# A change to a kernel

A Trainium2 kernel in Tile. Each change is traced through the code before it is run; then its result is given, and at the end why.

## The inputs

From the reference program:

~~~python
D_MODEL = 1024
BATCH = 1
SEQ = 512
DEPTH = 2
CTX_LEN = 256
GRID_W = 64
N_MOD = 6
RMS_EPS = 1e-6
NEG_INF = -1e30
D_POOL = D_MODEL // 2
POOL_WINDOWS = (2, 4, 8, 16)
D_POOL_GROUP = D_POOL // len(POOL_WINDOWS)
NA_HEAD_DIM = 64
D_NA = D_MODEL - D_POOL
NA_HEADS = D_NA // NA_HEAD_DIM
WIN_R = 8
WIN_C = 16
D_IN_EVEN = D_POOL + 3 * D_NA
RW_HEAD = 64
RW_HEADS = D_MODEL // RW_HEAD
DECAY_LORA = 64
AAA_LORA = 64
GATE_LORA = 128
GN_EPS = 64e-5
D_FF = 4 * D_MODEL
DEPTH_2 = 1
MLA_HEADS = 8
MLA_NOPE = 64
MLA_ROPE = 32
MLA_V = 64
MLA_Q_LORA = 512
MLA_KV_LORA = 256
DIL_HEADS = 8
DIL_HEAD_DIM = 64
DIL_PATTERNS = ((128, 1), (512, 4), (2048, 16))
DIL_WIDTH = DIL_HEADS * DIL_HEAD_DIM
MIX_WIDTH = MLA_HEADS * MLA_V + DIL_WIDTH
IN_COLS = MLA_Q_LORA + MLA_KV_LORA + MLA_ROPE + 3 * DIL_WIDTH
D_FF_2 = 2816
CONV_WIDTH = 3
ROPE_THETA = 10000.0
EPS = 1e-6
Q_BLOCK = 128
NEG_INF_2 = -1e30
_drawn_inputs = setup_inputs
def setup_inputs(seed=0):
    out = dict(first_inputs(seed))
    for name, value in second_inputs(seed + 1).items():
        if name != "x":
            out[name + "_2"] = value
    return out
def setup_inputs(seed=0):
    import zlib
    import numpy as np
    out = dict(_drawn_inputs(seed))
    spreads = {}
    factors = {'ev_rpb': 8.0,
     'rw_w1': 8.0,
     'rw_w2': 8.0,
     'rw_a0': 4.463,
     'rw_a1': 5.624,
     'rw_a2': 5.61,
     'rw_kk': 3.672,
     'rw_lnb': 8.0,
     'b_ada_2': 3.474,
     'g_mix_norm_2': 8.0,
     'g_q_lat_2': 8.0,
     'g_kv_lat_2': 8.0,
     'g_mla_q_nope_2': 8.0,
     'g_mla_q_pe_2': 8.0,
     'g_mla_k_nope_2': 8.0,
     'g_mla_k_pe_2': 8.0,
     'g_dil_q_2': 8.0,
     'g_dil_k_2': 8.0,
     'g_ffn_norm_2': 4.488,
     'b_conv_2': 8.0}
    for name, (base, spread) in spreads.items():
        noise = np.random.default_rng([zlib.crc32(name.encode()), seed]).standard_normal(out[name].shape)
        drawn = base * np.exp(spread * noise) if base else spread * noise
        out[name] = jnp.asarray(drawn.astype(out[name].dtype))
    for name, factor in factors.items():
        out[name] = (out[name] * factor).astype(out[name].dtype)
    return out
~~~

## The kernel

This version passes the check below. Parts that the changes do not touch are left out, as marked.

~~~python
import itertools
import math
from contextlib import ExitStack
import numpy as np
import concourse.bass as bass
import concourse.tile as tile
from concourse import mybir
F32 = mybir.dt.float32
F32R = mybir.dt.float32r
BF16 = mybir.dt.bfloat16
I32 = mybir.dt.int32
AF = mybir.ActivationFunctionType
ALU = mybir.AluOpType
AX = mybir.AxisListType
PSUM = bass.MemoryType.PSUM
DRAM = bass.MemoryType.DRAM
NX, NC_, D = 512, 256, 1024
NT = NX + NC_
NEG = -1e30
WSTART = (0, 8, 24, 32)
CH = 64
# ... lines 22 to 32 left out
def _cols_layout():
    names = [
        ("c", 8), ("cc", 8), ("c2", 8),
        ("adab0", 48), ("adab1", 48), ("adab2", 48),
        ("ng", 64), ("psc", 4), ("mu", 48),
        ("w0", 16), ("a0", 16), ("kk", 8), ("ka", 16), ("rk", 16), ("lng", 8), ("lnb", 8),
# ... lines 39 to 47 left out
CST = {}
def _consts():
    parts = {}
    p = np.arange(128)
    parts["ident"] = np.eye(128)
    parts["one"] = np.full((128, 1), 1.0)
# ... lines 54 to 56 left out
    parts["sel1"] = sel
    parts["sel64"] = sel / 64
    inve = np.zeros((4, 2, 8))
    for g, w in enumerate((2, 4, 8, 16)):
        tt = np.arange(64)
        cnt = np.clip(tt + w // 2, 0, 64) - np.clip(tt - w // 2, 0, 64)
        inve[g, 0], inve[g, 1] = 1.0 / cnt[:8], 1.0 / cnt[-8:]
    parts["inve"] = np.broadcast_to(inve.reshape(1, -1), (128, 64))
    q = p[:, None]
    x = np.arange(512)[None, :] - 384
    parts["mcaus"] = np.where(x <= q, 0.0, NEG)
    dist = q - x
    n = ((dist <= 128).astype(int) + (dist % 4 == 0) + (dist % 16 == 0)) * (dist >= 0)
    parts["mdil"] = np.where(n > 0, np.log(np.maximum(n, 1)), NEG)
    s = np.arange(64)
    strict = (s[:, None] < s[None, :]).astype(float)
    incl = (s[:, None] <= s[None, :]).astype(float)
# ... lines 74 to 80 stand in the diff
    parts["invf"] = np.broadcast_to(np.concatenate([d64, d32]), (128, 48))
    o = 0
    cols = []
    for k, v in parts.items():
        v = np.asarray(v, np.float32)
        CST[k] = (o, v.shape[1])
        o += v.shape[1]
        cols.append(v)
    return np.ascontiguousarray(np.concatenate(cols, 1))
CST_ARR = _consts()
def _na_index():
    idx = np.full((4, 128, 256), 15 * 31)
    for b in range(4):
        for r in range(8):
            for cl in range(16):
                c = 16 * b + cl
                cs = min(max(c - 8, 0), 48)
                for r2 in range(8):
                    for j in range(32):
                        c2 = WSTART[b] + j
                        if cs <= c2 < cs + 16:
                            idx[b, r * 16 + cl, r2 * 32 + j] = (r2 - r + 7) * 31 + (c2 - c + 15)
    return idx
def prep(inp):
# ... lines 105 to 107 left out
    a["cT"] = np.ascontiguousarray(g["ctx"][0].T.reshape(8, 128, NC_).transpose(1, 0, 2))
# ... lines 109 to 119 left out
    put("ng", _colv(g["norm_g"]))
# ... lines 121 to 124 left out
    put("w0", dj(g["rw_w0"][0]))
# ... lines 126 to 134 left out
    one = np.ones(64, np.float32)
# ... lines 136 to 142 left out
    a["cst"] = CST_ARR
# ... lines 144 to 156 left out
    for n in ("wr", "wk", "wv", "wo"):
        a[n] = _units(g["rw_" + n][0], 8, 256)
    lora = np.concatenate([g["rw_w1"][0, 0], g["rw_w1"][0, 1], g["rw_a1"][0, 0], g["rw_a1"][0, 1], g["rw_g1"][0]], 1)
    a["lora1"] = _units(lora, 8, 128)
# ... lines 161 to 181 left out
class Split:
    def __init__(self, pool, groups, tag="h", kb=8):
        self.t = {}
        for g, v, n, o in groups:
            self.t[g] = [pool.tile([128, kb, n], F32R, name=f"{tag}_{g}{p}", tag=f"{tag}_{g}{p}") for p in ("hi", "lo")]
    def tok(self, part, g):
        return self.t[g[0]][part][:, :, g[3] % NX:g[3] % NX + g[2]]
    def __call__(self, k, g):
        return [self.t[g[0]][p][:, k, g[3] % NX:g[3] % NX + g[2]] for p in (0, 1)]
class Scan:
    def __init__(self, prog):
        self.p, self.nc = prog, prog.nc
        nc = self.nc
        self.pools, self.side = [], {}
# ... lines 196 to 200 left out
        self.mreset = self.cp.tile([128, NT], BF16, name="mreset")
        nc.vector.memset(self.mreset, 1.0)
        nc.vector.memset(self.mreset[:, ::CH], 0.0)
        self.P = self.cp.tile([128, 2, NT // CH, 1 + CH], F32, name="P")
# ... lines 205 to 216 left out
    def pool(self, name, bufs, side="left"):
        q = self.p.tc.alloc_tile_pool(name=name, bufs=bufs, side=side)
        self.pools.append(q)
        self.side[q] = side
        return q
    def const(self, name):
        o, n = CST[name]
        t = self.cp.tile([128, n], F32, name="c_" + name)
        self.nc.sync.dma_start(t, self.p.i["cst"][:, o:o + n])
        return t
    def late(self):
        nc = self.nc
        self.p.psum_swap(("mm", "v"), b0=1, b1=1, y=2)
# ... lines 230 to 236 left out
    def interleave(self, work, steps, first=0):
        for k, i in enumerate(work):
            g = steps[first + k * (len(steps) - first) // len(work)]
# ... lines 240 to 246 left out
    def front(self, blk):
        nc = self.nc
        C0 = math.exp(-0.5)
        NP = NT // CH
        ident = self.p.cst("ident")
        rows = slice(blk * 128, (blk + 1) * 128)
# ... lines 253 to 259 left out
        def products(g, hd, Gs, bk):
# ... lines 261 to 263 left out
            for c0 in range(0, 4, nc_):
                cs = slice(c0, c0 + nc_)
# ... lines 266 to 268 left out
                for d in range(2):
                    o = dr[1 - d]
                    nc.vector.tensor_tensor(G[o, d, cs], ps[o, :, d, :], mask[o, 0:1].to_broadcast([64, nc_, CH]), ALU.mult)
                    a, us = d * 64, slice(hd * NP + p0 + c0, hd * NP + p0 + c0 + nc_)
                    nc.scalar.copy(Ld[a:a + 32, us, :], ps[a:a + 32, :, d, :])
                    nc.scalar.copy(Ld[a + 32:a + 64, us, 0:32], ps[a + 32:a + 64, :, d, 32:64])
                if g:
                    nc.vector.tensor_tensor(G[:, 6:8, cs].rearrange("p d c t -> p c d t"), ps[:, :, 2:4, :],
                                            mask[:, 1:2].unsqueeze(1).to_broadcast([128, nc_, 2, CH]), ALU.mult)
        def turn(g, Gs, bk):
            pt = self.p.pt("a")
            for c in range(4):
                nc.tensor.transpose(pt[:, c * 128:(c + 1) * 128], bk[g][:, c].rearrange("p a t -> p (a t)"), ident)
            b = 4 if g else 2
            nc.scalar.copy(Gs[g][:, b:b + 2].rearrange("p d c k -> p c d k"), pt.rearrange("p (c d k) -> p c d k", c=4, d=2))
        for hd in range(2):
# ... lines 285 to 291 left out
            cs = fp.tile([128, NT], F32, name="cs", tag="cs")
# ... lines 293 to 335 left out
    def rest(self, z=None):
# ... lines 337 to 339 left out
        rows = slice(blk * 128, (blk + 1) * 128)
# ... lines 341 to 396 left out
        def new_zu(p):
            t = self.zp.tile([128, 2, 2, 2, 64], F32, name="ZU", tag=f"ZU{blk % 2}")
            if p < NP:
                for d in range(2):
                    r = slice(64, 128) if d == 0 else slice(0, 64)
                    src = self.p.vt[d, p * CH:(p + 1) * CH, rows]
# ... lines 403 to 426 left out
                        nc.tensor.matmul(z3[dr[d], hd, :], self.p.cst("ident")[:, dr[d]], zu[:, d, 0, hd, :], start=True, stop=False)
# ... lines 428 to 445 left out
        for tt in range(4):
# ... lines 447 to 464 left out
class Prog:
# ... lines 466 to 468 left out
        self.side = None
    def tap(self, name, ap):
        if self.dbg is not None and name in self.dbg:
# ... lines 472 to 475 left out
    def cst(self, name):
        o, n = CST[name]
        return self.cstt[:, o:o + n]
    def pt(self, tag, shape=(128, 512)):
        return self.psp[tag].tile(list(shape), F32, name=tag, tag=tag)
    def wload(self, src, n, queue=None):
        raw = self.wrp.tile([128, 2048], F32, name="wr", tag="wr")
        (queue or self.nc.sync).dma_start(raw[:, :n], src)
        return raw
    def wsplit(self, src, n=2048, eng=None):
        nc = self.nc
        raw = self.wload(src, n)
        hi = self.wsp.tile([128, 2048], F32R, name="wh", tag="wh")
        lo = self.wsp.tile([128, 2048], F32R, name="wl", tag="wl")
        nc.scalar.copy(hi[:, :n], raw[:, :n])
        (eng or nc.vector).tensor_tensor(lo[:, :n], raw[:, :n], hi[:, :n], ALU.subtract)
        return hi, lo
    def mm3(self, out, lhs, rhs, first=True, last=True):
        mm = self.nc.tensor.matmul
        mm(out, lhs[0], rhs[0], start=first, stop=False)
        mm(out, lhs[0], rhs[1], start=False, stop=False)
        return mm(out, lhs[1], rhs[0], start=False, stop=last)
    def split_sb(self, hi, lo, src):
        self.nc.scalar.copy(hi, src)
        self.nc.vector.tensor_tensor(lo, src, hi, ALU.subtract)
# ... lines 501 to 510 left out
        for _ in range(1 if sqrt else 3):
# ... lines 512 to 522 left out
        for tt in range(nt):
            nc.tensor.matmul(bc[:, tt * 128:(tt + 1) * 128], rb[:, tt, :], self.cst("ident"), start=True, stop=True)
# ... lines 525 to 534 left out
        ps = self.pt(f"s{g}")
# ... lines 536 to 539 left out
                nc.tensor.matmul(ps[:, :256], self.cst("one").to_broadcast([128, 128]), sq, start=i == 0, stop=i == len(blocks) - 1)
# ... lines 541 to 554 left out
        for tt in range(2):
            nc.tensor.transpose(ps[:, 256 + tt * 128:384 + tt * 128], acc[:, tt * 128:(tt + 1) * 128], self.cst("ident"))
# ... lines 557 to 560 left out
        return self.bcast(r, 256, ps, rb=self.gt(g).rearrange("p (t k) -> p t k", t=2))
    def modulate(self, blocks, g, bc, acol, scol, hi, lo, f32=None):
# ... lines 563 to 580 left out
    def ada_vec(self, wname, bname, vecs, cgs, mod):
# ... lines 582 to 584 left out
        for cg in cgs:
            acc = [self.adap.tile([128, 256], F32, name=f"acc{v}", tag=f"acc{v}", bufs=self.ada_bufs) for v in range(nv)]
            for kq in range(4):
                raw = self.adap.tile([128, 2, 256], F32, name="adaw", tag="adaw", bufs=2)
# ... lines 589 to 614 left out
    def ada_pool(self, bufs):
        self.ada_bufs = bufs
        self.adap = self.tc.alloc_tile_pool(name=self.uniq("adap"), bufs=2, side="right")
# ... lines 618 to 620 left out
        ps = self.pt(self.adatag)
        for v in range(nv):
            for m in range(2):
                nc.tensor.transpose(ps[:, (m * nv + v) * 128:(m * nv + v + 1) * 128], acc[v][:, m * 128:(m + 1) * 128], self.cst("ident"))
# ... lines 625 to 641 left out
    def ada_first(self, act, mod):
# ... lines 643 to 648 left out
        for cg in range(8):
            if cg == 3:
                self.load_x()
            raws.append(room[cg] if cg < 6 else self.wrp.tile([128, 2048], F32, name="wr", tag="wr"))
# ... lines 653 to 655 left out
        for cg in range(8):
            raw = raws[cg]
# ... lines 658 to 673 left out
    def run(self):
        tc, nc = self.tc, self.nc
        with ExitStack() as ctx:
            E = ctx.enter_context
            self.const = E(tc.tile_pool(name="const", bufs=1))
            self.small = E(tc.tile_pool(name="small", bufs=3))
# ... lines 680 to 683 left out
            self.dram = E(tc.tile_pool(name="dram", bufs=1, space=DRAM))
# ... lines 685 to 687 left out
            self.cstt = c.tile([128, n], F32, name="cst")
# ... lines 689 to 713 left out
    def wpools(self, ctx, nr=2, ns=2):
        self.wrp = ctx.enter_context(self.tc.tile_pool(name="wrp", bufs=nr))
        if ns:
            self.wsp = ctx.enter_context(self.tc.tile_pool(name="wsp", bufs=ns))
    def vecs01(self):
        return self.silu[:, 0:2, :].rearrange("p v k -> p k v")
    def groups(self):
# ... lines 721 to 723 left out
    def stream(self, g):
        _, v, n, o = g
# ... lines 726 to 742 left out
    def layer0(self):
        tc, nc = self.tc, self.nc
        with ExitStack() as ctx:
            E = ctx.enter_context
# ... lines 747 to 754 left out
            groups = self.groups()
# ... lines 756 to 783 left out
    def proj_mid(self, layer, wname, cat, y, act, groups):
# ... lines 785 to 787 left out
        def products():
            for u, g in [(u, g) for u in range(2) for g in groups] + self.pair_order(2, fine):
                _, v, n, o = g
# ... lines 791 to 801 left out
    def mid(self, layer, done, y, act, groups):
# ... lines 803 to 814 left out
        for g in done or fine:
            _, v, n, o = g
# ... lines 817 to 825 left out
    def mlp(self, layer, h, y, groups):
# ... lines 827 to 832 left out
        with ExitStack() as ctx:
# ... lines 834 to 836 left out
            for j in range(8):
                fs = [[hp.tile([128, 2, nt], F32R, name=f) for f in ("fh", "fl")] for u in range(2)]
                w = {}
                for u, g in self.pair_order(0, fine) if j == 0 else [(u, g) for u in range(2) for g in groups]:
                    _, v, n, o = g
# ... lines 842 to 860 left out
                for u, g in self.pair_order(0, fine) if j == 7 else [(u, g) for u in range(2) for g in groups]:
                    _, v, n, o = g
# ... lines 863 to 883 left out
    def even_mixer(self, act, ap, kv, h):
        tc, nc = self.tc, self.nc
        vd = self.dram.tile([NX, 512], F32, name="v_rows")
# ... lines 887 to 890 left out
        groups = self.groups()
        def cols(ps, w, m, g):
            _, v, n, o = g
# ... lines 894 to 898 left out
        for u, g in self.pair_order(4, self.halves(groups)):
            _, v, n, o = g
# ... lines 901 to 910 left out
        self.side = self.ada_vec("ada0", "adab0", self.vecs01(), range(8, 20), self.mod[0])
        with ExitStack() as ctx:
            E = ctx.enter_context
            p1 = E(tc.tile_pool(name="ev1", bufs=2))
            p2 = E(tc.tile_pool(name="ev2", bufs=2))
# ... lines 916 to 936 left out
            for u in (2, 3):
                w = self.wsplit(self.i["evin"][u])
                for m in range(2):
                    mb = u * 2 + m - 4
                    for g in groups:
                        n = g[2]
                        ps = self.pt("mm")
# ... lines 944 to 952 left out
            def pooling():
                for u in (0, 1):
                    w = self.wsplit(self.i["evin"][u])
                    for m in range(2):
                        pss = [self.pt("mm") for g in groups]
                        for k in range(8):
                            s = slice(k * 256 + m * 128, k * 256 + (m + 1) * 128)
                            for ps, g in zip(pss, groups):
                                self.mm3(ps[:, :g[2]], (w[0][:, s], w[1][:, s]), h(k, g), k == 0, k == 7)
                            yield
                        for ps, g in zip(pss, groups):
                            self.pool_group(p1, u * 2 + m, ps, g[2], g[3], poolw, po)
            self.psum(mm=2, a=2, b=2, st=2)
# ... lines 966 to 968 left out
            for qt in range(2):
                self.attend(p2, qt, None, qP, kT, vd, vctx, *ahl)
            for b in range(4):
                self.attend(p2, None, b, qP, kT, vd, vctx, *ahl)
            for _ in self.fill:
                pass
            self.drain()
            phl = [t.rearrange("p a b -> p (a b)")[:, :4 * NT].rearrange("p (k t) -> p k t", k=4) for t in Split(act, groups[1:]).t["x"]]
            for gi in range(4):
                self.split_sb(phl[0][:, gi, :], phl[1][:, gi, :], po[:, gi, :])
        return lambda k, g: [(x[:, k] if k < 4 else a[:, k - 4])[:, g[3]:g[3] + g[2]] for x, a in zip(phl, ahl)]
    def pool_group(self, p2, gi, ps, n, o, poolw, po):
        nc = self.nc
        W = n + 16
        up = p2.tile([128, NX + 16], F32, name="up", tag="up", bufs=1)
        nc.gpsimd.memset(up[:, 0:8], 0.0)
        nc.gpsimd.memset(up[:, 8 + n:W], 0.0)
        nc.scalar.copy(up[:, 8:8 + n], ps[:, :n])
        cur, s0, s1, h = up, 0, W, 0
        for i in range(gi + 1):
            nxt = p2.tile([128, NX + 16], F32, name="psum_w", tag="psum_w")
# ... lines 990 to 993 left out
        t = p2.tile([128, NX + 16], F32, name="pool_t", tag="psum_w")
        e = self.cst("inve").rearrange("p (g s t) -> p g s t", g=4, s=2)
# ... lines 996 to 999 left out
        ps = self.pt("st")
        nc.tensor.matmul(ps[:, :n], poolw[:, gi * 128:(gi + 1) * 128], t[:, :n], start=True, stop=True)
        nc.scalar.activation(po[:, gi, o:o + n], ps[:, :n], AF.Copy, scale=self.col("psc", gi))
    def attend(self, p2, qt, b, qP, kT, vd, vctx, chi, clo):
        nc = self.nc
        O = self.pt("st")
        if b is not None:
            ws = WSTART[b]
            vwin = p2.tile([128, 2, 512], F32, name="vwin", tag="vwin")
            for r in range(8):
                nc.sync.dma_start(vwin[(r % 4) * 32:(r % 4) * 32 + 32, r // 4, :], vd[r * 64 + ws:r * 64 + ws + 32, :])
        for hb in range(4):
            if b is not None:
                nab = p2.tile([128, 2, 256], F32, name="nab", tag="nab")
                nc.sync.dma_start(nab, self.i["nab"][b][:, hb * 512:(hb + 1) * 512].rearrange("p (h k) -> p h k", h=2))
            es = []
            for hh in range(2):
                r = slice(hh * 64, hh * 64 + 64)
                S = self.pt("a")
                e = p2.tile([128, 512], F32, name="e", tag="e", bufs=3)
                m = p2.tile([128, 4], F32, name="m", tag="m", bufs=4)
                if b is None:
# ... lines 1022 to 1024 left out
                    nc.vector.tensor_reduce(m[:, 0:1], S[:, :256], AX.X, ALU.max, negate=True)
                    vs = [vctx[:, 0], vctx[:, 1]]
                else:
# ... lines 1028 to 1033 left out
                    nc.vector.tensor_reduce(m[:, 0:1], S, AX.X, ALU.max, negate=True)
# ... lines 1035 to 1038 left out
                es.append(e[:, :n])
            bi = self.pv(p2, O[:, hb * 128:(hb + 1) * 128], es, [[v[:, h * 64:(h + 1) * 64] for v in vs] for h in (hb * 2, hb * 2 + 1)])
            for _ in range(1 if b is None else 1 + hb % 2):
# ... lines 1042 to 1045 left out
        if b is None:
            o = NX + qt * 128
            dst = lambda t: t[:, :, o:o + 128]
            src = O.rearrange("p (k t) -> p k t", k=4)
        else:
            dst = lambda t: t[:, :, :NX].rearrange("p k (r b c) -> p k r b c", r=8, b=4)[:, :, :, b, :]
            src = O.rearrange("p (k r c) -> p k r c", k=4, r=8)
        self.split_sb(dst(chi), dst(clo), src)
    def pv(self, pool, out, es, vs):
# ... lines 1055 to 1057 left out
        for e in es:
            pt = self.pt("b")
            for i in range(n):
                nc.tensor.transpose(pt[:, i * 128:(i + 1) * 128], e[:, i * 128:(i + 1) * 128], self.cst("ident"))
            pT = pool.tile([128, 512], F32, name="pT", tag="pT", bufs=3)
            nc.any.tensor_copy(pT[:, :n * 128], pt[:, :n * 128])
            pTs.append(pT)
# ... lines 1065 to 1068 left out
    def layer1(self, bcs):
        tc, nc = self.tc, self.nc
        dt = lambda n, shape: self.dram.tile(shape, F32, name=n)
        self.b0, self.b1 = dt("b0", [16, 128, NT]), dt("b1", [16, 128, NT])
        self.rd, self.vd = dt("rd", [16, 128, NX]), dt("vd", [D, NX])
        self.vt = dt("vt", [2, NT, D])
        self.zd, self.gd, self.bd = dt("zd", [D, NX]), dt("gd", [D, NX]), dt("bd", [D, NX])
        self.sd, self.td = dt("sd", [16, 128, NT]), dt("td", [16, 128, NT])
        xd = dt("xd", [128, 8, NX])
        scan = self.features(self.make_cols(1, self.col("ng", 32, 8), 1, 0, True), bcs, xd)
# ... lines 1079 to 1098 left out
        for m in range(8):
            for n in range(2):
                ps, o = self.pt("a"), slice(n * 256, n * 256 + 256)
                for k in range(early):
                    bi = nc.tensor.matmul(ps[:, :256], wcol(m, k), z[:, k, o], start=k == 0, stop=k == early - 1)
                    work.append(bi.ins)
                nc.scalar.copy(yp[:, m, o], ps[:, :256])
        scan.interleave(work, scan.steps)
        scan.release("left")
        self.psum(mm=4, s0=1, s1=1, s2=1, b=1)
# ... lines 1109 to 1114 left out
        for g, _, n, o in self.halves(gr):
            for m in range(8):
                ps = self.pt("mm")
# ... lines 1118 to 1123 left out
        with ExitStack() as ctx:
            E = ctx.enter_context
# ... lines 1126 to 1129 left out
            self.side = self.ada_vec("ada2", "adab2", self.silu[:, 2:3, :].rearrange("p v k -> p k v"), range(24), self.mod[2])
            bcs = self.mlp(1, h, y, gr)
            self.bp.release()
        self.tap("x1", self.x)
        return bcs
    def features(self, A1, bcs, xd):
        tc, nc = self.tc, self.nc
        pool = lambda name, bufs: tc.alloc_tile_pool(name=self.uniq(name), bufs=bufs)
        self.wsp = pool("wsp", 2)
# ... lines 1139 to 1147 stand in the diff
        self.wrp = pool("wrp", 2)
        self.norms()
        parts = (("c", 0, NC_), ("x", 0, 255), ("x", 255, 257))
        for gi, (g, (_, o, n)) in enumerate(zip(self.halves(self.groups()), parts)):
            v = g[1]
            h, d = (hc, xc) if v else (hx, xx)
            hs = slice(1, 1 + NC_) if v else slice(g[3] + 1, g[3] + 257)
            self.modulate(self.stream(g), gi, bcs[gi], lambda i: A1[:, i, v:v + 1], lambda i: self.mod[1][:, i, v:v + 1], None, None,
                          f32=lambda i: h[:, i, hs])
            for i in range(8):
                e = d[:, i, o:o + n]
                nc.gpsimd.tensor_tensor(e, h[:, i, o:o + n], h[:, i, o + 2:o + n + 2], ALU.add)
                nc.vector.scalar_tensor_tensor(e, e, 0.5, h[:, i, o + 1:o + n + 1], ALU.mult, ALU.subtract)
        self.bp.release()
        nc.sync.dma_start(xd, self.x)
        self.xp.release()
        lp = pool("l1l", 1)
# ... lines 1165 to 1179 stand in the diff
            h, d = (hc, xc) if g == "c" else (hx, xx)
# ... lines 1181 to 1187 stand in the diff
        def split(t, n):
            hi, lo = (lp.tile([128, NT], F32R, name=k, tag=k, bufs=2) for k in ("lr_hi", "lr_lo"))
            self.split_sb(hi[:, :n], lo[:, :n], t[:, :n])
            return hi, lo
        def lora2(wname, t, bias, dst, sigmoid):
            hi, lo = t
            w = self.wsplit(self.i[wname])
            for h in range(16):
                s = slice(h * 128, (h + 1) * 128)
                u = p2.tile([128, NT], F32, name="lr_out", tag=("kblk", "kkblk", "rev")[h % 3])
                for o, n in ((0, 512), (512, 256)):
                    ps = self.pt("mm")
                    self.mm3(ps[:, :n], (w[0][:, s], w[1][:, s]), (hi[:, o:o + n], lo[:, o:o + n]))
                    nc.scalar.activation(u[:, o:o + n], ps[:, :n], AF.Tanh, scale=0.5, bias=bias[:, h:h + 1])
                if sigmoid:
                    nc.gpsimd.tensor_scalar(u, u, 0.5, 0.5, ALU.mult, ALU.add)
                nc.sync.dma_start(dst[h], u)
# ... lines 1205 to 1213 stand in the diff
            for b in range(8):
                s = slice(b * 128, (b + 1) * 128)
                ps = self.pt("mm")
                self.mm3(ps, (w[0][:, s], w[1][:, s]), (hi[:, :NX], lo[:, :NX]))
                u = p2.tile([128, NT], F32, name="g_out", tag=("kblk", "kkblk", "rev")[b % 3])
                nc.scalar.copy(u[:, :NX], ps)
                nc.sync.dma_start(self.gd[s, :], u[:, :NX])
        both_lora = ((1, 0, AF.Tanh), (4, 1, AF.Copy))
        pss = [(self.pt("mm"), self.pt("mm")) for _ in both_lora]
        for part in parts:
            for (j, u, _), ps in zip(both_lora, pss):
                lora(j, u, part, ps[part[0] == "x"])
        ts = []
        for (_, _, func), ps in zip(both_lora, pss):
            t = p2.tile([128, NT], F32, name="lr", tag="rev")
            evac_dir(t, ps[0], 0, NC_, func)
            evac_dir(t, ps[1], NC_, NX, func)
            ts.append(split(t, NT))
        lora2("w2bd", ts[0], hw[:, 0], self.sd, True)
        ps = self.pt("mm")
        lora(5, 2, ("x", 0, NX), ps)
        t = p2.tile([128, NT], F32, name="lr", tag="rev")
        nc.scalar.activation(t[:, :NX], ps, AF.Tanh, scale=0.5)
# ... lines 1237 to 1243 stand in the diff
            r = p2.tile([128, NT], F32, name="rev", tag="rev")
            if n == NT:
                nc.gpsimd.tensor_copy(r[:, 0:NC_][:, ::-1], src[:, 0:NC_])
                nc.gpsimd.tensor_copy(r[:, NC_:NT][:, ::-1], src[:, NC_:NT])
            else:
# ... lines 1249 to 1272 stand in the diff
            kc = self.col("kk", b)
            ss = self.pt("st")
            for i, (ps, o, n) in enumerate(((pss[0], 0, NC_), (pss[1], NC_, NX))):
                nc.scalar.copy(t[:, o:o + n], ps[:, :n])
                sq = self.tmp.tile([128, 512], F32, name="sq", tag="t")
                nc.scalar.activation(sq[:, :n], ps[:, :n], AF.Square, scale=kc)
                for tt in range(n // 128):
                    c = (o // 128 + tt) * 2
                    nc.tensor.matmul(ss[:, c:c + 2], sq[:, tt * 128:(tt + 1) * 128], self.cst("sel1"), start=True, stop=True)
            v = self.small.tile([128, 12], F32, name="kkv", tag="kkv")
            nc.vector.tensor_scalar(v, ss[:, :12], 1e-24, None, ALU.max)
            r = self.rsqrt_small(v, 12)
            for o, n in ((0, NC_), (NC_, NX)):
                bc = self.bcast(r[:, o // 64:(o + n) // 64], n, ng=2)
                nc.vector.scalar_tensor_tensor(kk[:, o:o + n], t[:, o:o + n], kc, bc[:, :n], ALU.mult, ALU.mult)
            rev(t, NT, b, self.b1, self.b0)
            rev(kk, NT, b, self.b0, self.b1)
        proj(wk, "wk", both, evac_k)
        def evac_r(b, pss):
            t = p2.tile([128, NT], F32, name="rblk", tag="kblk")
# ... lines 1293 to 1314 stand in the diff
        self.wrp = pool("wrp", 1)
# ... lines 1316 to 1322 stand in the diff
    def dense(self, ps, n, w, stride, off, act, o=0):
        hi, lo = act
        k1 = hi.shape[1]
        for k in range(k1):
            s = slice(k * stride + off, k * stride + off + 128)
            self.mm3(ps[:, :n], (w[0][:, s], w[1][:, s]), (hi[:, k, o:o + n], lo[:, k, o:o + n]), k == 0, k == k1 - 1)
    def rope_tables(self, p, t1):
        nc = self.nc
        pos, gn = t1.tile([128, 4], I32, name="pos"), t1.tile([128, 192], F32, name="grope")
        posf, invf = t1.tile([128, 4], F32, name="posf"), t1.tile([128, 48], F32, name="invf")
        o, n = CST["invf"]
        nc.sync.dma_start(pos, self.i["pos"])
        nc.sync.dma_start(gn, self.i["grope"].to_broadcast([128, 192]))
        nc.sync.dma_start(invf, self.i["cst"][:, o:o + n])
# ... lines 1337 to 1339 left out
        nc.vector.tensor_tensor(ang, posf.unsqueeze(2).to_broadcast(sh), invf.unsqueeze(1).to_broadcast(sh), ALU.mult)
# ... lines 1341 to 1356 left out
        for name, o, c0, half in (("qd", 0, 0, 32), ("kd", 64, 0, 32), ("q", 128, 32, 16), ("k", 160, 32, 16)):
            tabs = []
            for t, src in (("c", cos), ("s", sin)):
                tab = p.tile([128, 4, 2 * half], F32, name=t + name)
                for h in range(2):
                    g = gn[:, o + h * half:o + (h + 1) * half].unsqueeze(1).to_broadcast([128, 4, half])
                    d, x = tab[:, :, h * half:(h + 1) * half], src[:, :, c0:c0 + half]
# ... lines 1364 to 1366 left out
                tabs.append(tab)
            r[name] = tabs
        return r
    def head_sums(self, t2, x, v):
        nc = self.nc
        _, h, c = x.shape
        sq = t2.tile([128, 512], F32, name="sq", tag="sq")[:, :h * c].rearrange("p (h c) -> p h c", h=h)
        nc.scalar.activation(sq, x, AF.Square)
        nc.vector.tensor_reduce(v, sq, AX.X, ALU.add)
    def rope(self, t2, x, tabs, dst):
# ... lines 1377 to 1379 left out
        c, s = [t.unsqueeze(len(sh) - 2).to_broadcast(sh) for t in tabs]
# ... lines 1381 to 1388 left out
    def stage2(self, bcs):
# ... lines 1390 to 1392 left out
        with ExitStack() as ctx:
            E = ctx.enter_context
# ... lines 1395 to 1406 left out
            small, self.small = self.small, ctx1.enter_context(tc.tile_pool(name="s2small", bufs=3))
            with ExitStack() as ctx2:
                E2 = ctx2.enter_context
                h1 = E2(tc.tile_pool(name="s2h", bufs=1))
                A1 = self.make_cols(2, self.col("gmix", 0, 8), 1, 0, True)
                hi = h1.tile([128, 8, NX], F32R, name="h_hi")
                lo = h1.tile([128, 8, NX], F32R, name="h_lo")
                xg = self.halves((("x", 0, NX, 0),))
                self.norms()
                for gi, g in enumerate(xg):
                    ts = slice(g[3], g[3] + 256)
                    self.modulate(self.stream(g), gi, bcs[gi], lambda i: A1[:, i, 0:1], lambda i: mod[:, i, 0:1], hi[:, :, ts], lo[:, :, ts])
                tabs = self.rope_tables(p1, h1)
                self.psum(mm=4, s0=1, s1=1, t=2)
                lat = self.y
                for u in range(3):
                    w = self.wsplit(self.i["win2"][u])
                    for m in range(2):
                        ps = self.pt("mm")
                        self.dense(ps, NX, w, 256, m * 128, (hi, lo))
                        nc.scalar.copy(lat[:, u * 2 + m, :], ps)
                for o, k, hh, ll, gn in ((0, 4, qlh, qll, "gql"), (4, 2, kvh, kvl, "gkl")):
                    for gi, g in enumerate(xg):
                        ts = slice(g[3], g[3] + 256)
                        bl = [lat[:, o + i, ts] for i in range(k)]
                        bc = self.rms_bc(bl, gi)
                        self.modulate(bl, gi, bc, lambda i: self.col(gn, i), None, hh[:, :, ts], ll[:, :, ts])
                w = self.wsplit(self.i["wkpe"][0], 256)
                ps = self.pt("mm")
                for k in range(8):
                    s = slice(k * 32, (k + 1) * 32)
                    self.mm3(ps[0:32], (w[0][:, s], w[1][:, s]), (hi[:, k], lo[:, k]), k == 0, k == 7)
                kp = h1.tile([32, NX], F32, name="kp")
                nc.scalar.copy(kp, ps[0:32])
                later = []
                def key_pe():
                    ps = self.pt("t")
                    for tt in range(4):
                        nc.tensor.transpose(ps[:, tt * 32:(tt + 1) * 32], kp[:, tt * 128:(tt + 1) * 128], self.cst("ident")[0:32, 0:32])
                    x = ps[:, :128].rearrange("p (t c) -> p t c", t=4)
                    v = self.small.tile([128, 4], F32, name="kpev", tag="hnv")
                    self.head_sums(t2, x, v)
                    nc.vector.tensor_scalar(v, v, 1.0 / 32, 1e-6, ALU.mult, ALU.add)
                    self.rope(t2, x.unsqueeze(2), [t for t in tabs["k"]], kt.unsqueeze(2))
                    nc.vector.tensor_tensor(kt, kt, self.rsqrt_small(v, 4).unsqueeze(2).to_broadcast([128, 4, 32]), ALU.mult)
                later.append(key_pe)
                for u in (5, 6, 3, 4, 7, 8):
                    w = self.wsplit(self.i["win2"][u])
                    v = self.small.tile([128, 16], F32, name="hnv", tag="hnv")
                    ys = []
                    for th in range(2):
                        ps = self.pt("mm")
                        for t in range(2):
                            tt = th * 2 + t
                            ts = slice(tt * 128, (tt + 1) * 128)
                            for k in range(8):
                                s = slice(k * 256, (k + 1) * 256)
                                self.mm3(ps[:, t * 256:(t + 1) * 256], (hi[:, k, ts], lo[:, k, ts]), (w[0][:, s], w[1][:, s]), k == 0, k == 7)
                        if u >= 7:
                            nc.scalar.copy(vdt[:, th * 2:th * 2 + 2, (u - 7) * 256:(u - 6) * 256], ps.rearrange("p (t c) -> p t c", t=2))
# ... lines 1467 to 1471 left out
                        ys.append(y)
                    for f in later:
                        f()
                    later.clear()
# ... lines 1476 to 1479 left out
                    for th, y in enumerate(ys):
                        y3 = y.rearrange("p (h c) -> p h c", c=64)
                        nc.vector.tensor_tensor(y3, y3, r[:, th * 8:th * 8 + 8].unsqueeze(2).to_broadcast([128, 8, 64]), ALU.mult)
                    def turn(u=u, ys=ys):
                        for m in range(2):
                            ps = self.pt("t")
                            for tt in range(4):
                                nc.tensor.transpose(ps[:, tt * 128:(tt + 1) * 128], ys[tt // 2][:, tt % 2 * 256 + m * 128:tt % 2 * 256 + (m + 1) * 128],
                                                    self.cst("ident"))
# ... lines 1489 to 1491 left out
                            else:
                                nc.scalar.copy(KD[:, b], ps)
                    later.append(turn)
# ... lines 1495 to 1498 left out
            def turn_heads(ys, dst, h0, scale):
                for h in range(ys[0].shape[1]):
                    ps = self.pt("t")
                    for tt in range(4):
                        nc.tensor.transpose(ps[0:96, tt * 128:(tt + 1) * 128], ys[tt][:, h], self.cst("ident"))
                    nc.scalar.activation(dst[0:96, h0 + h], ps[0:96], AF.Copy, scale=scale[0:96])
            with ExitStack() as ctx2:
                yk = self.y.rearrange("p a b -> p (a b)")[:, :4 * 8 * 96].rearrange("p (t h c) -> p t h c", t=4, h=8)
                yq = ctx2.enter_context(tc.tile_pool(name="s2q", bufs=4))
                nc.gpsimd.tensor_copy(yk[:, :, :, 64:96], kt.unsqueeze(2).to_broadcast([128, 4, 8, 32]))
                w = self.wsplit(self.i["wkb"][0], 1024)
                v = self.small.tile([128, 32], F32, name="hnk", tag="hnk")
                pss = []
                for tt in range(4):
                    ps = self.pt("mm")
                    for k in range(2):
                        ts, s = slice(tt * 128, (tt + 1) * 128), slice(k * 512, (k + 1) * 512)
                        self.mm3(ps, (kvh[:, k, ts], kvl[:, k, ts]), (w[0][:, s], w[1][:, s]), k == 0, k == 1)
                    x = ps.rearrange("p (h c) -> p h c", c=64)
                    self.head_sums(t2, x, v[:, tt * 8:tt * 8 + 8])
                    pss.append(x)
# ... lines 1520 to 1527 left out
                for tt in range(4):
                    ps = self.pt("mm")
                    for k in range(2):
                        ts, s = slice(tt * 128, (tt + 1) * 128), slice(k * 512, (k + 1) * 512)
# ... lines 1532 to 1534 left out
                for u in range(2):
# ... lines 1536 to 1538 left out
                    for tt in range(4):
                        ps = self.pt("mm")
                        for k in range(4):
                            ts, s = slice(tt * 128, (tt + 1) * 128), slice(k * 384, (k + 1) * 384)
# ... lines 1543 to 1591 left out
        self.psum(mm=6, s0=1, s1=1)
        with ExitStack() as ctx:
            E = ctx.enter_context
# ... lines 1595 to 1597 left out
            hi, lo = p.tile([128, 8, NX], F32R, name="h_hi"), p.tile([128, 8, NX], F32R, name="h_lo")
            y = self.y
            for gi, g in enumerate(xg):
                bc = self.rms_bc(self.stream(g), gi)
                ts = slice(g[3], g[3] + 256)
# ... lines 1603 to 1638 left out
    def causal(self, t2, i, kind, mask, Q, K, vm, QD, KD, vdt, chi, clo):
# ... lines 1640 to 1642 left out
        O = self.pt("st")
# ... lines 1644 to 1677 left out
~~~

## The check

Each version is built for the chip and then run in the instruction-level simulator with its race detector on. The run must end, and the outputs must be finite and agree with the reference within bounds. A version can fail by a data race, a semaphore race, a deadlock, NaN or inf, wrong values, a read of memory that it has not written, or a refusal by the build. The simulator fills memory that was never written with NaN and refuses most reads of bytes that still belong to an earlier tile. Tile gives a tile its slot at its first write; tiles of one tag take their slots in the order in which the code first writes them, while other ready work may be reordered; a deadlock over slots is found when the kernel is built. The race detector takes semaphore waits and drains, with what follows from them, as order. Queue order serves between TensorE's matmuls and transposes, except in the row-tile case below; on another engine it does not order a compute instruction's write after an earlier compute instruction's read, whatever the distance. It also counts as data races, when nothing orders them, two engines on one PSUM bank and 32-partition quadrant, reads included; two matmuls from different row tiles of one tiling mode into one bank and quadrant; and two Pool instructions in which different Q7 cores both read or both write the same 16 partitions, the cores being counted from each operand's start partition. A wait on an engine's compute instruction covers its earlier compute instructions. Most reads of SBUF or PSUM bytes last written under another tensor's name are refused, padding included.

## Change 1, to the kernel above

~~~diff
--- before.py
+++ after.py
@@ -74,7 +74,6 @@
     blk = np.concatenate([strict, incl], 1)
     parts["mscan"] = np.concatenate([blk, blk], 0)
     parts["mdiag"] = np.tile(strict[:32, :32], (4, 1))
-    parts["cmat"] = np.eye(128) - (p[:, None] // 64 == p[None, :] // 64) / 64.0
     f32 = np.float32
     d64 = np.power(f32(10000.0), (f32(-2.0) * np.arange(32, dtype=f32) / f32(64)).astype(f32)).astype(f32)
     d32 = np.power(f32(10000.0), (f32(-2.0) * np.arange(16, dtype=f32) / f32(32)).astype(f32)).astype(f32)
@@ -1139,9 +1138,10 @@
         mp, p2, hp, xxp = pool("l1m", 1), pool("l1f", 2), pool("l1h", 1), pool("l1x", 1)
         hx, hc = hp.tile([128, 8, NX + 2], F32, name="hx"), hp.tile([128, 8, NC_ + 2], F32, name="hc")
         xc, xx = xxp.tile([128, 8, NC_], F32, name="xc"), xxp.tile([128, 8, NX], F32, name="xx")
-        lw = mp.tile([128, 8, NT], F32, name="lw", tag="mixh").rearrange("p a b -> p (a b)")
+        lw = [mp.tile([128, NT], F32, name="lw", tag="mixh", bufs=8 + 1) for _ in range(6)]
         for u in range(3):
-            nc.sync.dma_start(lw[:, u * 1024:(u + 1) * 1024], self.i["lora1"][u])
+            for k in range(2):
+                nc.sync.dma_start(lw[u * 2 + k][:, :512], self.i["lora1"][u, :, k * 512:(k + 1) * 512])
         for t, n in ((hx, NX), (hc, NC_)):
             nc.gpsimd.memset(t[:, :, 0:1], 0.0)
             nc.gpsimd.memset(t[:, :, n + 1:n + 2], 0.0)
@@ -1165,15 +1165,16 @@
         self.tmp = pool("tmp", 3)
         self.psum(mm=4, st=3, a=1)
         def mix(j, groups):
-            hi = mp.tile([128, 8, NT], F32R, name="mixh", tag="mixh")
-            lo = mp.tile([128, 8, NT], F32R, name="mixl", tag="mixl")
+            r = []
             for i in range(8):
+                hi, lo = (mp.tile([128, NT], F32R, name=k, tag=k, bufs=8 + 1) for k in ("mixh", "mixl"))
                 for g, v, n, o in groups:
                     h, d = (hc, xc) if g == "c" else (hx, xx)
                     t = self.tmp.tile([128, 512], F32, name="mix_t", tag="t")
                     nc.vector.scalar_tensor_tensor(t[:, :n], d[:, i, :], self.col("mu", j * 8 + i), h[:, i, 1:n + 1], ALU.mult, ALU.add)
-                    self.split_sb(hi[:, i, o:o + n], lo[:, i, o:o + n], t[:, :n])
-            return hi, lo
+                    self.split_sb(hi[:, o:o + n], lo[:, o:o + n], t[:, :n])
+                r.append((hi, lo))
+            return r
         both, xo = self.groups(), (("x", 0, NX, 0),)
         def lora(j, u, part, ps):
             g, o, n = part
@@ -1181,7 +1182,7 @@
             for i in range(8):
                 t = self.tmp.tile([128, 512], F32, name="mix_t", tag="t")
                 nc.vector.scalar_tensor_tensor(t[:, :n], d[:, i, o:o + n], self.col("mu", j * 8 + i), h[:, i, o + 1:o + n + 1], ALU.mult, ALU.add)
-                nc.tensor.matmul(ps[:, o:o + n], lw[:, u * 1024 + i * 128:u * 1024 + (i + 1) * 128], t[:, :n], start=i == 0, stop=i == 7)
+                nc.tensor.matmul(ps[:, o:o + n], lw[u * 2 + i // 4][:, i % 4 * 128:i % 4 * 128 + 128], t[:, :n], start=i == 0, stop=i == 7)
         def evac_dir(dst, ps, o, n, func):
             nc.scalar.activation(dst[0:64, o:o + n], ps[0:64, :n], func)
             nc.scalar.activation(dst[64:128, o:o + n][:, ::-1], ps[64:128, :n], func)
@@ -1205,9 +1206,6 @@
         hw = lp.tile([128, 2, 16], F32, name="hw")
         nc.vector.tensor_scalar(hw[:, 0, :], self.col("w0", 0, 16), 0.5, None, ALU.mult)
         nc.vector.tensor_scalar(hw[:, 1, :], self.col("a0", 0, 16), 0.5, None, ALU.mult)
-        cmat = mp.tile([128, 128], F32, name="cmat")
-        o, n = CST["cmat"]
-        nc.sync.dma_start(cmat, self.i["cst"][:, o:o + n])
         def gates(t):
             hi, lo = t
             w = self.wsplit(self.i["g2w"], 1024)
@@ -1237,7 +1235,7 @@
         nc.vector.tensor_scalar(t[:, :NX], t[:, :NX], 0.5, 0.5, ALU.mult, ALU.add)
         tg = split(t, NX)
         lora2("a2bd", ts[1], hw[:, 1], self.td, False)
-        first = lambda j, wname, groups: (self.wsplit(self.i[wname][0]), *mix(j, groups))
+        first = lambda j, wname, groups: (self.wsplit(self.i[wname][0]), mix(j, groups))
         wk = first(2, "wk", both)
         gates(tg)
         def rev(src, n, b, fwd, bwd):
@@ -1249,24 +1247,20 @@
                 nc.gpsimd.tensor_copy(r[:, 0:n][:, ::-1], src)
             nc.sync.dma_start(fwd[2 * b:2 * b + 2, 0:64, :], src)
             nc.sync.dma_start(bwd[2 * b:2 * b + 2, 64:128, :], r[:, :n])
-        def proj(first, wname, groups, evac, banks=4):
-            w0, hi, lo = first
-            ng = len(groups)
+        def proj(first, wname, groups, evac):
+            w, act = first
             for u in range(4):
-                w = self.wsplit(self.i[wname][u]) if u else w0
-                todo = [(m, g) for m in range(2) for g in groups]
-                n0 = banks if u == 0 else 1
-                pss = []
-                for part in (todo[:n0], *([q] for q in todo[n0:])):
-                    new = [self.pt("mm") for q in part]
+                if u:
+                    w = self.wsplit(self.i[wname][u])
+                for ms in ((0, 1),) if u == 0 else ((0,), (1,)):
+                    pss = [[self.pt("mm") for g in groups] for m in ms]
                     for k in range(8):
-                        for (m, (g, v, n, o)), ps in zip(part, new):
+                        for m, ps in zip(ms, pss):
                             s = slice(k * 256 + m * 128, k * 256 + (m + 1) * 128)
-                            self.mm3(ps[:, :n], (w[0][:, s], w[1][:, s]), (hi[:, k, o:o + n], lo[:, k, o:o + n]), k == 0, k == 7)
-                    had = len(pss) // ng
-                    pss += new
-                    for m in range(had, len(pss) // ng):
-                        evac(u * 2 + m, pss[m * ng:(m + 1) * ng])
+                            for (g, v, n, o), q in zip(groups, ps):
+                                self.mm3(q[:, :n], (w[0][:, s], w[1][:, s]), (act[k][0][:, o:o + n], act[k][1][:, o:o + n]), k == 0, k == 7)
+                    for m, ps in zip(ms, pss):
+                        evac(u * 2 + m, ps)
         def evac_k(b, pss):
             t = p2.tile([128, NT], F32, name="kblk", tag="kblk")
             kk = p2.tile([128, NT], F32, name="kkblk", tag="kkblk")
@@ -1293,22 +1287,45 @@
             nc.scalar.copy(t[:, :NX], pss[0])
             rev(t[:, :NX], NX, b, self.rd, self.rd)
         proj(first(0, "wr", xo), "wr", xo, evac_r)
-        def evac_v(b, pss):
-            t = p2.tile([128, NT], F32, name="vblk", tag="kblk")
-            for ps, o, n in ((pss[0], 0, NC_), (pss[1], NC_, NX)):
-                nc.scalar.copy(t[:, o:o + n], ps[:, :n])
-            nc.sync.dma_start(self.vd[b * 128:(b + 1) * 128, :], t[:, NC_:])
-            r = p2.tile([128, NT], F32, name="rev", tag="rev")
-            nc.gpsimd.tensor_copy(r[:, 0:NC_][:, ::-1], t[:, 0:NC_])
-            nc.gpsimd.tensor_copy(r[:, NC_:NT][:, ::-1], t[:, NC_:NT])
-            for d, src in enumerate((t, r)):
-                vt = p2.tile([128, 6, 128], F32, name="vtb", tag="kkblk")
-                for t0, tn in ((0, 2), (2, 4)):
-                    pt = self.pt("v")
-                    for tt in range(tn):
-                        nc.tensor.matmul(pt[:, tt * 128:(tt + 1) * 128], src[:, (t0 + tt) * 128:(t0 + tt + 1) * 128], cmat, start=True, stop=True)
-                    nc.scalar.copy(vt[:, t0:t0 + tn, :], pt[:, :tn * 128].rearrange("p (t k) -> p t k", k=128))
-                nc.sync.dma_start(self.vt[d, :, b * 128:(b + 1) * 128].rearrange("(t p) k -> p t k", p=128), vt)
+        def values(first):
+            w, act = first
+            later = lambda: None
+            for u in range(4):
+                if u:
+                    w = self.wsplit(self.i["wv"][u])
+                cs = slice(u * 256, (u + 1) * 256)
+                pairs = ((NX, 0, 0), (0, NC_, NC_ + 256), (256, NC_ + 256, NC_))
+                pss = [self.pt("mm") for _ in pairs]
+                for ks in (range(8),) if u else [(k,) for k in range(8)]:
+                    for ps, (o, _, _) in zip(pss, pairs):
+                        for t in range(2):
+                            for k in ks:
+                                s, q = slice(k * 256, (k + 1) * 256), slice(o + t * 128, o + (t + 1) * 128)
+                                self.mm3(ps[:, t * 256:(t + 1) * 256], (act[k][0][:, q], act[k][1][:, q]), (w[0][:, s], w[1][:, s]), k == 0, k == 7)
+                raw = []
+                for ps, (o, r0, r1) in zip(pss, pairs):
+                    p3 = ps.rearrange("p (h c) -> p h c", c=64)
+                    m = self.small.tile([128, 8], F32, name="vmean", tag="vmean")
+                    nc.vector.tensor_reduce(m, p3, AX.X, ALU.add)
+                    nc.vector.tensor_scalar(m, m, -1.0 / 64, None, ALU.mult)
+                    vt = p2.tile([128, NT], F32, name="vt", tag="kblk")[:, :512]
+                    nc.vector.tensor_tensor(vt.rearrange("p (h c) -> p h c", c=64), p3, m.unsqueeze(2).to_broadcast([128, 8, 64]), ALU.add)
+                    for d, rows in enumerate((self.vt[0, r0:r0 + 256, cs], self.vt[1, r1:r1 + 256, cs][::-1])):
+                        nc.sync.dma_start(rows.rearrange("(t p) k -> p t k", p=128), vt.rearrange("p (t k) -> p t k", t=2))
+                    if o < NX:
+                        raw.append(p2.tile([128, NT], F32, name="vraw", tag="rev")[:, :512])
+                        nc.scalar.copy(raw[-1], ps)
+                later()
+                def later(u=u, raw=raw):
+                    for m in range(2):
+                        ps = self.pt("v")
+                        for tt in range(4):
+                            nc.tensor.transpose(ps[:, tt * 128:(tt + 1) * 128], raw[tt // 2][:, tt % 2 * 256 + m * 128:tt % 2 * 256 + (m + 1) * 128],
+                                                self.cst("ident"))
+                        t = p2.tile([128, NT], F32, name="vblk", tag="kkblk")[:, :NX]
+                        nc.scalar.copy(t, ps)
+                        nc.sync.dma_start(self.vd[u * 256 + m * 128:u * 256 + (m + 1) * 128, :], t)
+            later()
         wv = first(3, "wv", both)
         for q in (self.tmp, lp, self.wrp, xxp, hp):
             q.release()
@@ -1316,7 +1333,7 @@
         self.psum(a=3, f=1, mm=3, v=1)
         scan = Scan(self)
         scan.front(0)
-        proj(wv, "wv", both, evac_v, 3)
+        values(wv)
         for q in (self.wrp, p2, mp, self.wsp):
             q.release()
         return scan
~~~

### Trace

1. The diff, hunk by hunk.
- `_consts`: `cmat` is removed, so the offset of the later `invf` shifts.
- `features`: `lw` becomes six `[128, NT]` F32 tiles of tag `mixh` with 9 buffers, filled by six DMAs.
- `mix`: one pair of `mixh`/`mixl` tiles per k instead of one large pair.
- `lora`: indexes the six `lw` tiles.
- The `cmat` tile and its DMA go.
- `first`: returns `(w, act)`.
- `proj`: loops over `ms`, with `act[k]`; the `banks` argument goes.
- `evac_v` becomes `values`, with tokens on partitions; it uses tags `mm`, `v`, `kblk`, `kkblk`, `rev`, `vmean` and DRAM `vt`, `vd`.
- The call becomes `values(wv)`.

2. Constants. `CST` is rebuilt from `parts`, and `invf` is fetched as `CST["invf"]`, so its shift follows. Printed readers of `cmat` were only the tile and `evac_v`, and both go. The size of `cstt` and the constants that `Scan` loads are in left-out lines.

3. `lw` tiles. The old column for unit u, block i was u*1024 + i*128. The new one is tile u*2 + i//4, column (i%4)*128. For u=0, i=0: tile 0, column 0. For u=1, i=5: tile 3, column 128, old 1024+640, and the DMA put source columns 512..1023 into tile 3, so 640 lands at 128. For u=2, i=7: tile 5, column 384. All reads stay inside the 512 columns written.

4. Slots of `mixh`. Six of nine slots hold `lw`. `mix(2)` needs eight: three go at once, five wait for the last `lora` reads, which stand earlier in the code. `mix(0)` takes one free slot and then those that the `wk` projection frees; that projection is already traced before `mix(0)`, since `proj(wk, ...)` stands before `first(0, ...)`. `mix(3)` likewise follows `wr`. `mixl` has the same count without `lw`. No wait points forward.

5. Space. `mixh` and `mixl` grow from 24576 to 27648 bytes each, less 512 for `cmat`: 5632 bytes more per partition in `mp`. The total cannot be formed, as some of the other pools are left out.

6. `proj`, k trips. At u=0, `ms=(0,1)` with two groups takes four `mm` tiles, and `self.psum(mm=4, ...)` gives four. Each accumulation has its own tile, and two live tiles never share a bank, so interleaving over k leaves each group's start alone in its bank. For u>=1 two tiles per m. With `xo` it is one tile per m. `evac_k` still gets `[c, x]` in the order of `groups`, and the column offsets come from `o`. This place holds.

7. `values`, row map. `attend` puts context at `NX + qt * 128`, so the act tile has image tokens at 0..511 and context at 512..767. Pair (512, 0, 0): context to rows 0..255 in both directions, reversed in d=1. Pair (0, 256, 512): tokens 0..255 to vt[0] 256..511, and reversed to 512..767; token 0 goes to 767, as 256+511-0 requires. Pair (256, 512, 256): token 511 goes to row 256. The map agrees with the old `rev`.

8. Centring. The old `cmat` subtracted the mean of each 64-channel head. The new reduce sums 64 columns for 8 heads of `ps`, scales by -1/64 and adds. Each Vector instruction takes at most one PSUM input, with `m` in SBUF. The operands are legal and the arithmetic is equivalent.

9. Slots of `rev`. `p2` has two buffers, and each unit makes two `raw` tiles. At u=1 the new `raw` copies stand before `later()`, which reads u=0's `raw`. Does this deadlock? The u=0 transposes need only the old `raw`, the `v` bank and `ident`, and nothing of u=1; they are ready work that may run ahead of the blocked copy. `vblk` in `kkblk` depends on those transposes alone. No cycle among tags: `v` and `kkblk` are first written only by `later` here, and `mm` of u=1 is freed after its last reads, which no u=0 transpose waits on. The closure in `later` captures `u` and `raw` by default argument, so the right unit is stored. The transpose index for tt=3, m=1 is raw[1], columns 384..511, inside 512.

10. `values`, accumulation at u=0. The loop is `for ks in ... [(k,) for k in range(8)]`, then `for ps`, then `for t in range(2)`, then `for k in ks`. `ps` is one bank of 512 fp32, and t=0 and t=1 are its two halves over the same 128 partitions. Do two groups stay open together?
- ks=(0,), t=0: `mm3` with start=True clears the bank's bits, writes columns 0..255 and adds two more products. Bits 0..255 set.
- ks=(0,), t=1: `mm3` with start=True on columns 256..511. The Trainium skill's page "PSUM — Partial Sum Buffer" states that the start flag clears the written-bits of the whole 2 KiB bank over the quadrants written, not just the addressed columns. Bits 0..255 are now clear, the data kept.
- ks=(1,), t=0: start=False on columns 0..255. With clear bits the first product overwrites, so the k=0 sum is dropped. Its second and third products add, as do k=2..7.
- ks=(1,), t=1: bits 256..511 are set, so it adds correctly.
- ks=(7,): both halves end; t=0 holds k=1..7, t=1 holds k=0..7.
This repeats in all three `ps` tiles. TensorE writes land in issue order, so no schedule that keeps the dependences avoids it.

11. Does u>=1 share it? There `ks` is `range(8)`, so t=0 finishes all eight k before t=1 starts. Clearing bits after a finished group loses no data. Only u=0 is hit: value channels 0..255, tokens 0..127 of each 256-token pair.

12. Size of the loss. One of eight 128-wide blocks of the contraction is missing, about a third of the root-mean-square of those values for comparable blocks. It goes into `vt` and `vd`, thus into the scan and output path. The numbers stay finite, and nothing unwritten is read.

13. Remaining places. The `vt` DMAs write disjoint rows and columns with a contiguous last dimension; the reversed rows are a step on the DRAM side, and the Trainium skill does not say that such a step is barred. The `ps` reads by VectorE and ScalarE share a bank, which Tile serialises.

14. Weighing. By the PSUM page, the wrong partial sum of step 10 follows on every schedule. The unformed space total and the reversed DRAM pattern are only possible. The forecast is a run that ends with finite values outside the bounds.

Verdict before the run: it gives wrong values (chance of passing: 4 in 100).

### Result

The version was refused by the build.

~~~text
ValueError: I-13251: neuron-cc cannot compile the DMA traced at kernel.py:1314. Its destination access pattern on vt_10638 is [[-1024, 128], [-131072, 2], [1, 256]] ([step, count] in elements, after Bass reshaped it to match the other side), starting at element 1047552. Dim 0 has a step of -1024, and only a later dim may step backwards through DRAM. Issue one DMA for each step of dim 0, or copy in forward order and reorder afterwards (a matmul with a flipped identity reverses the partitions of finite values).
  line 1692, in kernel: r = run_bass_kernel_spmd(nc, [{f"in_{k}_dram": v for k, v in arrays.items()}], core_ids=[0])
~~~

## Trying a fix

The build refuses a DMA into `vt` whose dim 0 steps -1024. Its start, 1047552, is 768*1024 + 255*1024: row 255 of `vt[1]`, from `r1` = 0, `u` = 0, the context pair. The `[::-1]` on `self.vt[1, r1:r1 + 256, cs]` reverses rows, and `rearrange` then puts p first, giving [-1024, 128], [-131072, 2], [1, 256]. The change brought this in when tokens moved onto partitions; step 13 let it stand. A repair must reverse partitions on chip: token t*128+p belongs in row r1+(1-t)*128+(127-p). A flipped identity does it, with the halves swapped. One DMA per step would need 128 per pair. Step 10's interleaved halves stay a fault behind the refusal; making t the outer loop finishes one half before the other starts.

~~~diff
--- before.py
+++ after.py
@@ -1207,4 +1207,6 @@
         nc.vector.tensor_scalar(hw[:, 0, :], self.col("w0", 0, 16), 0.5, None, ALU.mult)
         nc.vector.tensor_scalar(hw[:, 1, :], self.col("a0", 0, 16), 0.5, None, ALU.mult)
+        flip = mp.tile([128, 128], F32, name="flip")
+        nc.gpsimd.tensor_copy(flip[:, ::-1], self.cst("ident"))
         def gates(t):
             hi, lo = t
@@ -1297,10 +1299,11 @@
                 pairs = ((NX, 0, 0), (0, NC_, NC_ + 256), (256, NC_ + 256, NC_))
                 pss = [self.pt("mm") for _ in pairs]
-                for ks in (range(8),) if u else [(k,) for k in range(8)]:
-                    for ps, (o, _, _) in zip(pss, pairs):
-                        for t in range(2):
+                for t in range(2):
+                    for ks in (range(8),) if u else [(k,) for k in range(8)]:
+                        for ps, (o, _, _) in zip(pss, pairs):
                             for k in ks:
                                 s, q = slice(k * 256, (k + 1) * 256), slice(o + t * 128, o + (t + 1) * 128)
                                 self.mm3(ps[:, t * 256:(t + 1) * 256], (act[k][0][:, q], act[k][1][:, q]), (w[0][:, s], w[1][:, s]), k == 0, k == 7)
+                later()
                 raw = []
                 for ps, (o, r0, r1) in zip(pss, pairs):
@@ -1311,10 +1314,14 @@
                     vt = p2.tile([128, NT], F32, name="vt", tag="kblk")[:, :512]
                     nc.vector.tensor_tensor(vt.rearrange("p (h c) -> p h c", c=64), p3, m.unsqueeze(2).to_broadcast([128, 8, 64]), ALU.add)
-                    for d, rows in enumerate((self.vt[0, r0:r0 + 256, cs], self.vt[1, r1:r1 + 256, cs][::-1])):
-                        nc.sync.dma_start(rows.rearrange("(t p) k -> p t k", p=128), vt.rearrange("p (t k) -> p t k", t=2))
+                    pr = self.pt("v")
+                    for t in range(2):
+                        nc.tensor.matmul(pr[:, (1 - t) * 256:(2 - t) * 256], flip, vt[:, t * 256:(t + 1) * 256], start=True, stop=True)
+                    vr = p2.tile([128, NT], F32, name="vrev", tag="kblk")[:, :512]
+                    nc.scalar.copy(vr, pr)
+                    for rows, src in ((self.vt[0, r0:r0 + 256, cs], vt), (self.vt[1, r1:r1 + 256, cs], vr)):
+                        nc.sync.dma_start(rows.rearrange("(t p) k -> p t k", p=128), src.rearrange("p (t k) -> p t k", t=2))
                     if o < NX:
                         raw.append(p2.tile([128, NT], F32, name="vraw", tag="rev")[:, :512])
                         nc.scalar.copy(raw[-1], ps)
-                later()
                 def later(u=u, raw=raw):
                     for m in range(2):
~~~

Both `vt` DMAs now step forward, and each half of a `ps` bank is summed to its end before the next start. The flip passes through the single `v` bank and a `kblk` slot; `later()` now stands before the new `raw` copies, so no slot of `rev` or `v` waits on later code. `flip` costs 512 bytes per partition, what `cmat` took, making `mp` 6144 bytes larger than before. That unformed space total is the main risk. Chance of passing: 77 in 100.

The patched version passed the check.

The run confirms that the patched version builds and agrees with the reference in the simulator; it was not run on a chip. The patch cures the fault. The `t` order and the moved `later()` were not tested alone. "A repair must reverse partitions on chip" is too strong: the message also allows one DMA per step. Given up: the second half of unit 0 starts only after the first half has used all eight k. Each pair also takes two more matmuls and a copy, and `vr` shares `kblk` with `vt`.

## Why change 1 failed

The deciding rule comes from the message: dim 0 of a DRAM pattern may not step backwards, only a later dim may. Before the change, `evac_v` reversed tokens as columns on chip, with `[:, ::-1]`, and both directions went to DRAM in forward order.

The sum of step 10 has its own rule, from the Trainium skill's page on PSUM: a start flag clears the written-bits of the whole bank over the quadrants written, so a half that is still open when the other half sets the flag loses its sum so far at its next product. The old `proj` gave each group its own `mm` tile.

On a chip. The build refuses this version, so no program exists and nothing reaches a chip.

The trace in hindsight. Step 13 went wrong. It met the reversed DMA and let it pass. The operand's legality was assumed, and the pattern after the rearrange was never written out, so the sign of its partition dim went unseen. The earlier code, as far as it is printed, reversed only columns on chip, as in `r[:, 0:n][:, ::-1]`, so this kind of access had no printed precedent. Step 7 checked where the reversed rows land, not whether such a DMA can be built.

Step 14 then ranked the reversed pattern below the sum of step 10, although a build refusal comes before any value is computed. It called the pattern only possible and forecast a run that ends with finite values; both were false, as the build refuses that pattern and no run took place.

The finding of step 10 follows from the skill page on PSUM, but no run shows it alone. The patched version does not have that order: with `for t in range(2)` outermost, the half `t=0` is finished before `t=1` opens with its start flag.

To carry over. When a change adds `[::-1]` to a DRAM side of a DMA, write out the step and count of each dim after the rearrange and look at the sign of dim 0 before judging the values.
